# A change to a kernel

A Trainium2 kernel in Tile. Each change is traced through the code before it is run; then its result is given, and at the end why.

## The inputs

From the reference program:

~~~python
D_MODEL = 1024
BATCH = 1
SEQ = 1024
DEPTH = 1
PLE_DIM = 256
A_WIDTH = D_MODEL // 4
A_DK = 64
A_DV = 64
A_HEADS = A_WIDTH // A_DV
A_CHUNK = 16
B_WIDTH = D_MODEL // 4
B_CH = 64
B_GROUPS = B_WIDTH // B_CH
B_CHUNK = 128
C_WIDTH = D_MODEL // 2
C_NOPE = 64
C_ROPE = 32
C_V = 64
C_HEADS = C_WIDTH // C_V
C_Q_RANK = 384
C_KV_RANK = 256
Q_BLOCK = 128
ROPE_THETA = 10000.0
MIX_WIDTH = A_WIDTH + B_WIDTH + C_WIDTH
IN_SIZES = (A_WIDTH, A_WIDTH, A_WIDTH, A_WIDTH, B_WIDTH, B_WIDTH, C_Q_RANK, C_KV_RANK, C_ROPE)
IN_COLS = sum(IN_SIZES)
IN_SPLITS = tuple(int(s) for s in np.cumsum(IN_SIZES)[:-1])
D_FF = int(math.ceil(8 * D_MODEL / 3 / 256)) * 256
LN_EPS = 1e-5
RMS_EPS = 1e-6
DEEPNORM_ALPHA = (2 * DEPTH) ** 0.25
DEEPNORM_BETA = (8 * DEPTH) ** -0.25
kernel_name = "hybrid_hgrn2_sgu_mla_deepnorm"
_first_inputs = setup_inputs
_narrow_inputs = setup_inputs
~~~

The reference program's inputs, by name, type and shape:

~~~text
x: float32 [1, 1024, 1024]
p: float32 [1, 1, 1024, 256]
positions: int32 [1, 1024]
ln_in_g: float32 [1024]
ln_in_b: float32 [1024]
w_in: float32 [1, 1024, 2208]
hgrn_lb_logits: float32 [1, 256]
hgrn_norm_g: float32 [1, 256]
sgu_ln_g: float32 [1, 256]
sgu_ln_b: float32 [1, 256]
sgu_w_s: float32 [1, 4, 128, 128]
sgu_b_s: float32 [1, 4, 128]
mla_q_norm_g: float32 [1, 384]
mla_w_uq: float32 [1, 384, 768]
mla_kv_norm_g: float32 [1, 256]
mla_w_ukv: float32 [1, 256, 1024]
w_out: float32 [1, 1024, 1024]
ln1_g: float32 [1, 1024]
ln1_b: float32 [1, 1024]
w_gate_up: float32 [1, 1024, 5632]
w_down: float32 [1, 2816, 1024]
ple_w_gate: float32 [1, 1024, 1024]
ple_w_proj: float32 [1, 256, 1024]
ln2_g: float32 [1, 1024]
ln2_b: float32 [1, 1024]
~~~

## The kernel

This version passes the check below. Parts that the changes do not touch are left out, as marked.

~~~python
import math
from contextlib import ExitStack
import numpy as np
import concourse.bass as bass
import concourse.tile as tile
from concourse import mybir
F32 = mybir.dt.float32
F32R = mybir.dt.float32r
BF16 = mybir.dt.bfloat16
I32 = mybir.dt.int32
AF = mybir.ActivationFunctionType
ALU = mybir.AluOpType
AX = mybir.AxisListType
P = 128
S = 1024
D = 1024
NT = S // P
NK = D // P
FF = 2816
NF = FF // P
LN_EPS = 1e-5
RMS_EPS = 1e-6
ALPHA = 2.0 ** 0.25
QSCALE = 96.0 ** -0.5
NEG = -1e30
LEVELS = (1, 2, 4, 8, 16, 32, 64)
PARTS = ((0, 3), (3, 6), (6, 9), (9, 12), (12, 15), (15, 18), (18, 22))
INV2PI = 1.0 / (2.0 * math.pi)
PIECES = []
_rest = INV2PI
for _i in range(5):
    _step = 2.0 ** (-14 - 12 * _i)
    _c = round(_rest / _step) * _step
    PIECES.append(_c)
    _rest -= _c
MAG1 = 1.5 * 2.0 ** 35
MAG2 = 1.5 * 2.0 ** 23
def build(tc, A, out):
    nc = tc.nc
    ctx = ExitStack()
    with ctx:
        cp = ctx.enter_context(tc.tile_pool(name="cp", bufs=1))
        mp = ctx.enter_context(tc.tile_pool(name="mp", bufs=1))
        pp = ctx.enter_context(tc.tile_pool(name="pp", bufs=1, space=bass.MemoryType.PSUM))
        dp = ctx.enter_context(tc.tile_pool(name="dp", bufs=1, space=bass.MemoryType.DRAM))
        uid = [0]
        def nm(s):
            uid[0] += 1
            return f"{s}_{uid[0]}"
        def pg(shape=(P, 1024), dt=F32, n="pg"):
            return mp.tile(list(shape), dt, tag="pg", name=nm(n), bufs=8)
        def big(shape, dt=F32, n="big"):
            return mp.tile(list(shape), dt, tag="big", name=nm(n), bufs=4)
        def hslot(shape, dt=F32R, n="hs"):
            return mp.tile(list(shape), dt, tag="hs", name=nm(n), bufs=4)
        def smt(tag, bufs):
            def f(shape, dt=F32, n=tag):
                return mp.tile(list(shape), dt, tag=tag, name=nm(n), bufs=bufs)
            return f
        sm = smt("smM", 2)
        smX = smt("smX", 1)
        smS = smt("smS", 4)
        smH = smt("smH", 3)
        def ld(shape, dt=F32, n="ld"):
            return mp.tile(list(shape), dt, tag="ld", name=nm(n), bufs=2)
        def ti(tag, w=8, bufs=4):
            return mp.tile([P, w], F32, tag="ti" + tag, name=nm("ti" + tag), bufs=bufs)
        def psu(n="u"):
            return pp.tile([P, 1024], F32, tag="u", name=nm(n), bufs=2)
        def psb(n="b"):
            return pp.tile([P, 512], F32, tag="b", name=nm(n), bufs=2)
        def psc(n="c"):
            return pp.tile([P, 512], F32, tag="c", name=nm(n), bufs=1)
        def psd(n="d"):
            return pp.tile([P, 512], F32, tag="d", name=nm(n), bufs=1)
        def dram(shape, n):
            return dp.tile(list(shape), F32, name=nm(n))
        mm = nc.tensor.matmul
        act = nc.scalar.activation
        V = nc.vector
        G = nc.gpsimd
        dma = nc.sync.dma_start
        def sub_lo(eng, lo, src, hi):
            eng.tensor_tensor(out=lo, in0=src, in1=hi, op=ALU.subtract)
        npage = [0]
        def wpage(src, w=1024, gain=None):
            raw = mp.tile([P, 1024], F32, tag="raw", name=nm("raw"), bufs=3)
            dma(out=raw[:, :w], in_=src)
            hi = mp.tile([P, 1024], F32R, tag="W", name=nm("whi"), bufs=10)
            lo = mp.tile([P, 1024], F32R, tag="W", name=nm("wlo"), bufs=10)
            npage[0] += 1
            if gain is None:
                nc.scalar.copy(out=hi[:, :w], in_=raw[:, :w])
                sub_lo(G if npage[0] % 4 == 0 else V, lo[:, :w], raw[:, :w], hi[:, :w])
            else:
                act(out=hi[:, :w], in_=raw[:, :w], func=AF.Copy, scale=gain)
                V.scalar_tensor_tensor(out=lo[:, :w], in0=raw[:, :w], scalar=gain, in1=hi[:, :w],
                                       op0=ALU.mult, op1=ALU.subtract)
            return hi, lo
        def const(name, shape, dt=F32):
            t = cp.tile(list(shape), dt, name=nm(name))
            dma(out=t, in_=A[name])
            return t
        mhalf = cp.tile([P, 8], F32, name="mhalf")
        G.memset(mhalf, -0.5)
        def rstd_of(r, var, eps, mul=1.0):
            G.tensor_scalar(out=r, in0=var, scalar1=mul, scalar2=eps, op0=ALU.mult, op1=ALU.add)
            G.tensor_tensor(out=r, in0=r, in1=mhalf[:, :r.shape[1]], op=ALU.pow)
        def ln_stats(src, width, tag):
            k = width // min(width, 512)
            w = width // k
            st = mp.tile([P, k, 6], F32, tag="bn" + tag, name=nm("bnst"), bufs=1)
            for i in range(k):
                V.bn_stats(out=st[:, i, :], in_=src[:, i * w:(i + 1) * w])
            t = ti(tag)
            V.bn_aggr(out=t[:, 0:2], in_=st)
            rstd_of(t[:, 2:3], t[:, 1:2], LN_EPS)
            return t
        def ln_apply(dst, src, t, g, b, eng=None):
            if eng is not None:
                V.scalar_tensor_tensor(out=t[:, 3:4], in0=t[:, 0:1], scalar=-1.0, in1=t[:, 2:3],
                                       op0=ALU.mult, op1=ALU.mult)
                act(out=dst, in_=src, func=AF.Identity, scale=t[:, 2:3], bias=t[:, 3:4])
                V.tensor_tensor(out=dst, in0=dst, in1=g, op=ALU.mult)
                eng.tensor_tensor(out=dst, in0=dst, in1=b, op=ALU.add)
                return
            V.scalar_tensor_tensor(out=dst, in0=src, scalar=t[:, 0:1], in1=g, op0=ALU.subtract, op1=ALU.mult)
            V.scalar_tensor_tensor(out=dst, in0=dst, scalar=t[:, 2:3], in1=b, op0=ALU.mult, op1=ALU.add)
        def to_hT(src, t, hThi, hTlo):
            ps = psu("hT")
            for k in range(NK):
                nc.tensor.transpose(out=ps[:, k * P:(k + 1) * P], in_=src[:, k * P:(k + 1) * P], identity=ident)
            v = ps.rearrange("p (k n) -> p k n", k=NK)
            c = (t % 4) * P
            dh = hThi[t // 4][:, :, c:c + P]
            nc.scalar.copy(out=dh, in_=v)
            V.tensor_tensor(out=hTlo[t // 4][:, :, c:c + P], in0=v, in1=dh, op=ALU.subtract)
        def new_hT():
            hi = [hslot([P, NK, 512], n="hThi") for _ in range(2)]
            lo = [hslot([P, NK, 512], n="hTlo") for _ in range(2)]
            return hi, lo
        h_d = [dram([P, D], "h_d") for _ in range(NT)]
        pl_d = [dram([P, D], "pl_d") for _ in range(NT)]
        v_d = [dram([P, 2, 256], "v_d") for _ in range(NT // 2)]
        g_d = [dram([P, 2, 256], "g_d") for _ in range(NT // 2)]
        cn_d = [dram([P, 672], "cn_d") for _ in range(NT)]
        mix_d = [dram([4, P, NK, P], "mix_d") for _ in range(2)]
        qn_d = [dram([P, 2, S], "qn_d") for _ in range(4)]
        qr_d = [dram([P, 2, S], "qr_d") for _ in range(2)]
        kn_d = [dram([P, 2, S], "kn_d") for _ in range(4)]
        kr_d = dram([32, 2, S], "kr_d")
        pT = []
        wp = []
        def ple_pair(k):
            hl = big([P, 2, S], F32R, n="pT")
            for pairs, name, hi, lo, eng in ((pT, "pT", hl[:, 0, :], hl[:, 1, :], V),
                                             (wp, "w_pp", pg(dt=F32R, n="wph"), pg(dt=F32R, n="wpl"), G)):
                raw = mp.tile([P, 1024], F32, tag="raw", name=nm("raw"), bufs=3)
                dma(out=raw, in_=A[name][k])
                nc.scalar.copy(out=hi, in_=raw)
                sub_lo(eng, lo, raw, hi)
                pairs.append((hi, lo))
        def x_load(t):
            xt = pg(n="x")
            dma(out=xt, in_=A["x"][t])
            return xt
        xts = [x_load(0)]
        ple_pair(0)
        ple_pair(1)
        lnin = big([P, 2, D], n="lnin")
        dma(out=lnin[:, 0, :], in_=A["lnin"][0:1, :].partition_broadcast(P))
        dma(out=lnin[:, 1, :], in_=A["lnin"][1:2, :].partition_broadcast(P))
        ident = const("ident", [P, P])
        xts.append(x_load(1))
        hThi, hTlo = new_hT()
        def ple(t, hf):
            ps = (psc, psd)[hf]("ple")
            c = slice(hf * 512, hf * 512 + 512)
            tc_ = slice(t * P, (t + 1) * P)
            for k in range(2):
                mm(ps, pT[k][0][:, tc_], wp[k][0][:, c], start=(k == 0), stop=False)
                mm(ps, pT[k][0][:, tc_], wp[k][1][:, c], start=False, stop=False)
                mm(ps, pT[k][1][:, tc_], wp[k][0][:, c], start=False, stop=(k == 1))
            o = smH([P, 512], n="plo")
            nc.scalar.copy(out=o, in_=ps)
            dma(out=pl_d[t][:, c], in_=o)
        def w_in_T(i):
            return wpage(A["w_inT"][i])
        def nat_mm(ps, t, pages, width):
            n = 0
            for (hi, lo, ks) in pages:
                for j, k in enumerate(ks):
                    th = hThi[t // 4][:, k, (t % 4) * P:(t % 4 + 1) * P]
                    tl = hTlo[t // 4][:, k, (t % 4) * P:(t % 4 + 1) * P]
                    wh = hi[:, j * width:(j + 1) * width]
                    wl = lo[:, j * width:(j + 1) * width]
                    mm(ps, th, wh, start=(k == 0), stop=False)
                    mm(ps, th, wl, start=False, stop=False)
                    mm(ps, tl, wh, start=False, stop=(k == NK - 1))
# ... lines 200 to 210 left out
        def x_tile(t):
            xt = xts[t] if t < len(xts) else x_load(t)
            mv = ln_stats(xt, D, "l")
            ln_apply(xt, xt, mv, lnin[:, 0, :], lnin[:, 1, :], V)
            dma(out=h_d[t], in_=xt)
            to_hT(xt, t, hThi, hTlo)
        ai_pages = nat_pages("w_ai", 512, 2)
        norm_g = cp.tile([P, 256], F32, name="norm_g")
        dma(out=norm_g, in_=A["rows256"][0:1, 2, :].partition_broadcast(P))
# ... lines 220 to 232 left out
        dma(out=cmaskf, in_=A["cmask"])
        cmask = cp.tile([P, P], BF16, name="cmask")
        V.tensor_copy(out=cmask, in_=cmaskf)
        identb = cp.tile([P, P], BF16, name="identb")
        V.tensor_copy(out=identb, in_=ident)
        lbt = cp.tile([P, 8], F32, name="lbt")
        dma(out=lbt[:, 0:2], in_=A["lbl"])
        V.tensor_tensor(out=lbt[:, 2:4], in0=lbt[:, 0:2], in1=lbt[:, 0:2], op=ALU.subtract)
        act(out=lbt[:, 2:4], in_=lbt[:, 2:4], func=AF.Exp)
        V.reciprocal(out=lbt[:, 4:6], in_=lbt[:, 2:4])
        V.tensor_tensor(out=lbt[:, 4:6], in0=lbt[:, 4:6], in1=lbt[:, 2:4], op=ALU.mult)
        V.tensor_tensor(out=lbt[:, 6:8], in0=lbt[:, 4:6], in1=lbt[:, 4:6], op=ALU.subtract)
        V.tensor_scalar(out=lbt[:, 2:4], in0=lbt[:, 6:8], scalar1=-1.0, scalar2=1.0, op0=ALU.mult, op1=ALU.add)
        pos_i = const("pos", [P, NT], I32)
        invf = cp.tile([P, 16], F32, name="invf")
        dma(out=invf, in_=A["invf"][0:1, :].partition_broadcast(P))
        posf = cp.tile([P, NT], F32, name="posf")
        V.tensor_copy(out=posf, in_=pos_i)
        NP_ = len(PIECES)
# ... lines 252 to 255 left out
        V.tensor_tensor(out=ang.rearrange("p (t f) -> p t f", f=16),
                        in0=posf[:, :, None].to_broadcast([P, NT, 16]),
                        in1=invf[:, None, :].to_broadcast([P, NT, 16]), op=ALU.mult)
        angr = trg[:, 128:256].bitcast(F32R)
        V.tensor_copy(out=angr, in_=ang)
        V.tensor_tensor(out=ang, in0=ang, in1=angr, op=ALU.subtract)
        U = big([P, 2 * NP_, P], n="U")
# ... lines 263 to 270 left out
        V.tensor_reduce(out=turn, in_=U.rearrange("p i n -> p n i"), axis=AX.X, op=ALU.add)
        tr = trg[:, 384:512]
        V.tensor_scalar(out=tr, in0=turn, scalar1=MAG2, scalar2=MAG2, op0=ALU.add, op1=ALU.subtract)
        V.tensor_tensor(out=turn, in0=turn, in1=tr, op=ALU.subtract)
        V.tensor_scalar(out=turn, in0=turn, scalar1=2.0 * math.pi, scalar2=3.1415925, op0=ALU.mult, op1=ALU.min)
        V.tensor_scalar(out=turn, in0=turn, scalar1=-3.1415925, scalar2=None, op0=ALU.max)
        V.scalar_tensor_tensor(out=tr, in0=turn, scalar=-1.0, in1=turn, op0=ALU.mult, op1=ALU.max)
        V.tensor_scalar(out=tr, in0=tr, scalar1=-1.0, scalar2=math.pi / 2, op0=ALU.mult, op1=ALU.add)
        t3 = turn.rearrange("p (t f) -> p t f", f=16)
        c3 = tr.rearrange("p (t f) -> p t f", f=16)
        c4 = c3[:, :, None, :].to_broadcast([P, NT, 4, 16])
        t4 = t3[:, :, None, :].to_broadcast([P, NT, 4, 16])
# ... lines 283 to 286 left out
        CS = []
        for nmx, src in (("C", C4), ("S", S4)):
# ... lines 289 to 295 left out
        CT, ST = CS
        def T_mm(pss, page):
            hi, lo = page
            for k in range(NK):
                wh = hi[:, k * P:(k + 1) * P]
                wl = lo[:, k * P:(k + 1) * P]
                for hf in range(2):
                    mm(pss[hf], wh, hThi[hf][:, k, :], start=(k == 0), stop=False)
                    mm(pss[hf], wh, hTlo[hf][:, k, :], start=False, stop=False)
                for hf in range(2):
                    mm(pss[hf], wl, hThi[hf][:, k, :], start=False, stop=(k == NK - 1))
# ... lines 307 to 335 left out
        dma(out=mski, in_=A["lmask"])
        masks = cp.tile([P, 64 * len(LEVELS)], mybir.dt.uint8, name="masks")
        V.tensor_copy(out=masks, in_=mski)
# ... lines 339 to 350 left out
        HF = S // 2
        for hf in range(2):
# ... lines 353 to 356 left out
        T = [[Fg[g][:, hf * HF:(hf + 1) * HF] for hf in range(2)] for g in range(2)]
        Tl = [pg(n="Tl") for _ in range(2)]
        Toff = 0
        for li, l in enumerate(LEVELS):
# ... lines 361 to 387 left out
            Toff += n
        def put_mix(src, t, nt, k0, psf, smf):
            w = nt * 256
            ps = psf("mx")
            for j in range(2 * nt):
                nc.tensor.transpose(out=ps[:, j * P:(j + 1) * P], in_=src[:, j * P:(j + 1) * P], identity=ident)
            m = smf([P, 512], n="m")
            nc.scalar.copy(out=m[:, :w], in_=ps[:, :w])
            for j in range(nt):
                dma(out=mix_d[t // 4][t % 4 + j, :, k0:k0 + 2, :],
                    in_=m[:, j * 256:(j + 1) * 256].rearrange("p (k n) -> p k n", k=2))
# ... lines 399 to 437 left out
        dma(out=wsT, in_=A["wsT"])
        sgu_g = sgp[:, 512:768]
        sgu_b = sgp[:, 768:1024]
        dma(out=sgu_g, in_=A["rows256"][0:1, 0, :].partition_broadcast(P))
        dma(out=sgu_b, in_=A["rows256"][0:1, 1, :].partition_broadcast(P))
        triu = sm([P, P], n="triu")
        dma(out=triu, in_=A["triu"])
        G.tensor_tensor(out=wsT, in0=wsT, in1=triu[:, None, :].to_broadcast([P, 4, P]), op=ALU.mult)
# ... lines 446 to 507 left out
        V.tensor_scalar(out=gq, in0=gq, scalar1=QSCALE, scalar2=None, op0=ALU.mult)
# ... lines 509 to 512 left out
        dma(out=perm, in_=A["perm"])
# ... lines 514 to 532 left out
        def cq_of(a, k, c):
            return cqT[k][:, a, c]
        def ck_of(a, k, c):
            return ckT[:, a, k, c]
        def lat_T(pss, pages, col, cT, nk):
            for k in range(nk):
                hi, lo = pages[k]
# ... lines 540 to 547 left out
        def put_T(pss, dst):
            for hf in range(2):
                hl = pg([P, 2, 512], F32R, n="phl")
                nc.scalar.copy(out=hl[:, 0, :], in_=pss[hf])
                V.tensor_tensor(out=hl[:, 1, :], in0=pss[hf], in1=hl[:, 0, :], op=ALU.subtract)
                dma(out=dst[:, :, hf * 512:hf * 512 + 512], in_=hl.bitcast(F32))
# ... lines 554 to 556 left out
        for t in range(NT):
# ... lines 558 to 567 left out
            V.tensor_tensor(out=v4[:, :, 1, :], in0=p3, in1=v4[:, :, 0, :], op=ALU.subtract)
        def rotate(src, n, hf, dst):
            c = slice(hf * 512, hf * 512 + 512)
            a = smS([P, 512], n="ra")
# ... lines 572 to 581 left out
        def qk_load(h):
            qk = hslot([P, 4, S], n="qk")
            r0 = (h % 2) * 64
            r1 = (h % 4) * 32
            dma(out=qk[64:96, 0:2, :].bitcast(F32), in_=qr_d[h // 4][r1:r1 + 32])
            dma(out=qk[0:64, 2:4, :].bitcast(F32), in_=kn_d[h // 2][r0:r0 + 64])
            dma(out=qk[64:96, 2:4, :].bitcast(F32), in_=kr_d)
            dma(out=qk[0:64, 0:2, :].bitcast(F32), in_=qn_d[h // 2][r0:r0 + 64])
            return qk
        def q_rope(j):
            pu = psu("qa")
            pa = [pu[:, 0:512], pu[:, 512:1024]]
            lat_T(pa, uq, 512 + j * P, cq_of, 3)
            for hf in range(2):
                rotate(pa[hf], P, hf, qr_d[j])
        def k_nope(i):
            pss = [psb("kn"), psb("kn")]
            lat_T(pss, ukv, i * P, ck_of, 2)
            put_T(pss, kn_d[i])
        def q_nope(i):
            pu = psu("qn")
            pss = [pu[:, 0:512], pu[:, 512:1024]]
            lat_T(pss, uq, i * P, cq_of, 3)
            put_T(pss, qn_d[i])
# ... lines 606 to 608 left out
        for hf in range(2):
# ... lines 610 to 616 left out
        for h in range(8):
# ... lines 618 to 621 left out
            for ix, i in enumerate((1, 0, 2, 3)):
                PTh = big([P, 8, 256], F32R, n="PTh")
                PTl = big([P, 8, 256], F32R, n="PTl")
                for c in range(2):
# ... lines 626 to 651 left out
                    for j0 in range(0, qb + 1, 4):
                        j1 = min(qb + 1, j0 + 4)
                        npt[0] += 1
                        pt = (psb if npt[0] % 3 else psc)("pt")
                        for j in range(j0, j1):
                            nc.tensor.transpose(out=pt[:, (j - j0) * P:(j - j0 + 1) * P],
                                                in_=pr[:, j * P:(j + 1) * P], identity=ident)
                        w = (j1 - j0) * P
                        src = pt[:, :w].rearrange("p (j n) -> p j n", n=P)
                        dh = PTh[:, j0:j1, c * P:(c + 1) * P]
                        nc.scalar.copy(out=dh, in_=src)
                        V.tensor_tensor(out=PTl[:, j0:j1, c * P:(c + 1) * P], in0=src, in1=dh, op=ALU.subtract)
                if ix % 2 == 0:
                    pa = psd("av")
                co = (i % 2) * 256
                nj = 2 * i + 2
                for j in range(nj):
                    c0 = P if j == nj - 1 else 0
                    vs = V2[j // 4][:, j % 4, h * P:(h + 1) * P]
                    mm(pa[:, co + c0:co + 256], vs, PTh[:, j, c0:], start=(j == 0), stop=False)
                    mm(pa[:, co + c0:co + 256], vs, PTl[:, j, c0:], start=False, stop=(j == nj - 1))
                if ix % 2 == 1:
                    ta = smS([P, 512], n="ta")
                    nc.scalar.copy(out=ta[0:64, :], in_=pa[64:128, :])
                    V.tensor_tensor(out=ta[0:64, :], in0=pa[0:64, :], in1=ta[0:64, :], op=ALU.add)
                    dma(out=mix_d[i // 2][:, r0:r0 + 64, 4 + h // 2, :].rearrange("t r n -> r t n"),
                        in_=ta[0:64, :].rearrange("r (t n) -> r t n", n=P))
        r_t = [pg(n="r") for _ in range(NT)]
        ln1 = None
        for hf in range(2):
            wo = [wpage(A["w_out"][hf * 4 + u]) for u in range(4)]
            if hf == 1:
                ln1 = big([P, 2, D], n="ln1")
                dma(out=ln1[:, 0, :], in_=A["ln1"][0:1, :].partition_broadcast(P))
                dma(out=ln1[:, 1, :], in_=A["ln1"][1:2, :].partition_broadcast(P))
                h1hi, h1lo = new_hT()
            cs = slice(hf * 512, hf * 512 + 512)
            for t in range(NT):
                mx = big([P, 2, NK, P], F32R, n="mixT")
                mr = mx[:, 1].bitcast(F32)
                dma(out=mr, in_=mix_d[t // 4][t % 4])
                nc.scalar.copy(out=mx[:, 0], in_=mr)
                sub_lo(V, mx[:, 1], mr, mx[:, 0])
                hx = ld([P, 512], n="hx")
                dma(out=hx, in_=h_d[t][:, cs])
                ps = psb("op")
                for k in range(NK):
                    wh = wo[k // 2][0][:, (k % 2) * 512:(k % 2) * 512 + 512]
                    wl = wo[k // 2][1][:, (k % 2) * 512:(k % 2) * 512 + 512]
                    mm(ps, mx[:, 0, k, :], wh, start=(k == 0), stop=False)
                    mm(ps, mx[:, 0, k, :], wl, start=False, stop=False)
                    mm(ps, mx[:, 1, k, :], wh, start=False, stop=(k == NK - 1))
                V.scalar_tensor_tensor(out=r_t[t][:, cs], in0=hx, scalar=ALPHA, in1=ps, op0=ALU.mult, op1=ALU.add)
                if hf == 1:
                    mv = ln_stats(r_t[t], D, "l")
                    ln_apply(r_t[t], r_t[t], mv, ln1[:, 0, :], ln1[:, 1, :], G if t < 7 else V)
                    to_hT(r_t[t], t, h1hi, h1lo)
        hThi, hTlo = h1hi, h1lo
        for q in range(4):
            pg_ = [wpage(A["w_pg"][q * 2 + u]) for u in range(2)]
            cs = slice(q * 256, q * 256 + 256)
            for t in range(NT):
                pl = smH([P, 256], n="pl")
                dma(out=pl, in_=pl_d[t][:, cs])
                pgt = psb("pgt")
                nat_mm(pgt[:, :256], t, [(pg_[u][0], pg_[u][1], list(range(4 * u, 4 * u + 4))) for u in range(2)], 256)
                sg = smS([P, 256], n="sg")
                act(out=sg, in_=pgt[:, :256], func=AF.Sigmoid)
                V.tensor_tensor(out=sg, in0=pl, in1=sg, op=ALU.mult)
                V.scalar_tensor_tensor(out=r_t[t][:, cs], in0=r_t[t][:, cs], scalar=ALPHA, in1=sg,
                                       op0=ALU.mult, op1=ALU.add)
        for pi, (f0, f1) in enumerate(PARTS):
            last = pi == len(PARTS) - 1
            acts = []
            for f in range(f0, f1):
                wg = wpage(A["w_gu"][f])
                pgu = psu("gate")
                T_mm([pgu[:, 0:512], pgu[:, 512:1024]], wg)
                wu = wpage(A["w_gu"][NF + f])
                pup = [psb("up"), psb("up")]
                T_mm(pup, wu)
                ac = big([P, 2, S], F32R, n="act")
                for hf in range(2):
                    c = slice(hf * 512, hf * 512 + 512)
                    sl = sm([P, 512], n="sil")
                    act(out=sl, in_=pgu[:, c], func=AF.Silu)
                    V.tensor_tensor(out=sl, in0=pup[hf], in1=sl, op=ALU.mult)
                    nc.scalar.copy(out=ac[:, 0, c], in_=sl)
                    V.tensor_tensor(out=ac[:, 1, c], in0=sl, in1=ac[:, 0, c], op=ALU.subtract)
                acts.append(ac)
            wd = [wpage(A["w_dn"][f]) for f in range(f0, f1)]
            if last:
                ln2 = hslot([P, 2, D], F32, n="ln2")
                dma(out=ln2[:, 0, :], in_=A["ln2"][0:1, :].partition_broadcast(P))
                dma(out=ln2[:, 1, :], in_=A["ln2"][1:2, :].partition_broadcast(P))
            for t in range(NT):
                ps = psu("dn")
                tc_ = slice(t * P, (t + 1) * P)
                nf = f1 - f0
                for k in range(nf):
                    ah, al = acts[k][:, 0, tc_], acts[k][:, 1, tc_]
                    for hf in range(2):
                        c = slice(hf * 512, hf * 512 + 512)
                        mm(ps[:, c], ah, wd[k][0][:, c], start=(k == 0), stop=False)
                        mm(ps[:, c], ah, wd[k][1][:, c], start=False, stop=False)
                    for hf in range(2):
                        c = slice(hf * 512, hf * 512 + 512)
                        mm(ps[:, c], al, wd[k][0][:, c], start=False, stop=(k == nf - 1))
                V.tensor_tensor(out=r_t[t], in0=r_t[t], in1=ps, op=ALU.add)
                if last:
                    mv = ln_stats(r_t[t], D, "l")
                    ln_apply(r_t[t], r_t[t], mv, ln2[:, 0, :], ln2[:, 1, :])
                    dma(out=out[t], in_=r_t[t])
def _layout(inp):
    a = {k: np.asarray(v) for k, v in inp.items()}
    c = np.ascontiguousarray
    f32 = np.float32
    r = {}
    r["x"] = c(a["x"].reshape(NT, P, D))
    r["pT"] = c(a["p"].reshape(S, 256).T.reshape(2, P, S))
    r["pos"] = c(a["positions"].reshape(NT, P).T)
    r["lnin"] = c(np.stack([a["ln_in_g"], a["ln_in_b"]]))
    r["ln1"] = c(np.stack([a["ln1_g"][0], a["ln1_b"][0]]))
    r["ln2"] = c(np.stack([a["ln2_g"][0], a["ln2_b"][0]]))
    r["rows256"] = c(np.stack([a["sgu_ln_g"][0], a["sgu_ln_b"][0], a["hgrn_norm_g"][0]])[None])
    r["lbl"] = c(a["hgrn_lb_logits"][0].reshape(2, P).T)
    w = a["w_in"][0]
    cq, cf, ci, cg, bu, bv, q0, kv0, kr0 = 0, 256, 512, 768, 1024, 1280, 1536, 1920, 2176
    def tpages(m):
        n = m.shape[1] // P
        return c(m.reshape(m.shape[0] // P, P, n, P).transpose(2, 1, 0, 3).reshape(n, P, -1))
    def npages(m, per):
        k, wd = m.shape[0] // P, m.shape[1]
        m = m.reshape(k, P, wd)
        n = -(-k // per)
        o = np.zeros((n, P, per * wd), f32)
        for i in range(n):
            for j in range(per):
                if i * per + j < k:
                    o[i, :, j * wd:(j + 1) * wd] = m[i * per + j]
        return o
    r["w_inT"] = tpages(np.concatenate([w[:, cf:cf + 256], w[:, cq:cq + 256]], 1))
    r["w_ai"] = npages(w[:, ci:ci + 512], 2)
    r["w_b"] = npages(w[:, bu:bu + 512], 2)
    r["w_cq"] = npages(w[:, q0:q0 + 384], 2)
    r["w_ck"] = npages(w[:, kv0:kv0 + 288], 3)
    r["wsT"] = c(a["sgu_w_s"][0].transpose(2, 0, 1))
    r["bsT"] = c(a["sgu_b_s"][0].T)
# ... lines 800 to 803 left out
    rope = uq[:, :, 64:].reshape(384, 256)
    r["w_uq"] = c(np.concatenate([nope, rope], 1).reshape(3, P, 768))
    ukv = a["mla_w_ukv"][0].reshape(256, 8, 128)
    r["w_ukv"] = c(np.concatenate([ukv[:, :, :64].reshape(256, 512), ukv[:, :, 64:].reshape(256, 512)], 1)
                   .reshape(2, P, 1024))
    wo = a["w_out"][0]
    r["w_out"] = np.concatenate([npages(wo[:, :512], 2), npages(wo[:, 512:], 2)], 0)
    wg = a["ple_w_gate"][0]
    r["w_pg"] = np.concatenate([npages(wg[:, i * 256:(i + 1) * 256], 4) for i in range(4)], 0)
    wp = a["ple_w_proj"][0]
    r["w_pp"] = c(wp.reshape(2, P, D))
    r["w_gu"] = tpages(a["w_gate_up"][0])
    r["w_dn"] = c(a["w_down"][0].reshape(NF, P, D))
    r["ident"] = np.eye(P, dtype=f32)
    r["perm"] = c(np.eye(P, dtype=f32)[np.arange(P) ^ 16])
    r["invf"] = (f32(10000.0) ** (-np.arange(0, 32, 2, dtype=f32) / f32(32))).astype(f32)[None]
    s = np.arange(P)
    r["triu"] = (s[:, None] <= s[None, :]).astype(f32)
    r["cmask"] = np.where(s[None, :] <= s[:, None], f32(0), f32(NEG)).astype(f32)
    lm = []
    for l in LEVELS:
        tcol = s.reshape(-1, 2, l)[:, 1, :].reshape(-1)
        blk = tcol // (2 * l)
        ok = (s[:, None] // (2 * l) == blk[None, :]) & ((s[:, None] // l) % 2 == 0)
        lm.append(ok.astype(np.int32))
    r["lmask"] = c(np.concatenate(lm, 1))
    return r
def kernel(**inputs):
    import concourse.bacc as bacc
    from concourse.bass_utils import run_bass_kernel_spmd
    arrays = _layout(inputs)
    nc = bacc.Bacc("TRN2", target_bir_lowering=False, num_devices=1)
    A = {n: nc.dram_tensor(f"in_{n}_dram", v.shape, mybir.dt.from_np(v.dtype), kind="ExternalInput").ap()
         for n, v in arrays.items()}
    out = nc.dram_tensor("out_0_dram", (NT, P, D), F32, kind="ExternalOutput").ap()
# ... lines 839 to 843 left out
~~~

## The check

Each version is built for the chip and then run in the instruction-level simulator with its race detector on. The run must end, and the outputs must be finite and agree with the reference within bounds. A version can fail by a data race, a semaphore race, a deadlock, NaN or inf, wrong values, a read of memory that it has not written, or a refusal by the build. The simulator fills memory that was never written with NaN and refuses most reads of bytes that still belong to an earlier tile. Tile gives a tile its slot at its first write; tiles of one tag take their slots in the order in which the code first writes them, while other ready work may be reordered; a deadlock over slots is found when the kernel is built. The race detector takes semaphore waits and drains, with what follows from them, as order. Queue order serves between TensorE's matmuls and transposes, except in the row-tile case below; on another engine it does not order a compute instruction's write after an earlier compute instruction's read, whatever the distance. It also counts as data races, when nothing orders them, two engines on one PSUM bank and 32-partition quadrant, reads included; two matmuls from different row tiles of one tiling mode into one bank and quadrant; and two Pool instructions in which different Q7 cores both read or both write the same 16 partitions, the cores being counted from each operand's start partition. A wait on an engine's compute instruction covers its earlier compute instructions. Most reads of SBUF or PSUM bytes last written under another tensor's name are refused, padding included.

## Change 1, to the kernel above

~~~diff
--- before.py
+++ after.py
@@ -24,7 +24,6 @@
 QSCALE = 96.0 ** -0.5
 NEG = -1e30
 LEVELS = (1, 2, 4, 8, 16, 32, 64)
-PARTS = ((0, 3), (3, 6), (6, 9), (9, 12), (12, 15), (15, 18), (18, 22))
 INV2PI = 1.0 / (2.0 * math.pi)
 PIECES = []
 _rest = INV2PI
@@ -40,8 +39,10 @@
     ctx = ExitStack()
     with ctx:
         cp = ctx.enter_context(tc.tile_pool(name="cp", bufs=1))
-        mp = ctx.enter_context(tc.tile_pool(name="mp", bufs=1))
-        pp = ctx.enter_context(tc.tile_pool(name="pp", bufs=1, space=bass.MemoryType.PSUM))
+        wpool = ctx.enter_context(tc.tile_pool(name="wpool", bufs=1))
+        front = ExitStack()
+        mp = front.enter_context(tc.tile_pool(name="mp", bufs=1, reuse_waits="tile"))
+        pp = front.enter_context(tc.tile_pool(name="pp", bufs=1, space=bass.MemoryType.PSUM, reuse_waits="tile"))
         dp = ctx.enter_context(tc.tile_pool(name="dp", bufs=1, space=bass.MemoryType.DRAM))
         uid = [0]
         def nm(s):
@@ -64,7 +65,7 @@
         def ld(shape, dt=F32, n="ld"):
             return mp.tile(list(shape), dt, tag="ld", name=nm(n), bufs=2)
         def ti(tag, w=8, bufs=4):
-            return mp.tile([P, w], F32, tag="ti" + tag, name=nm("ti" + tag), bufs=bufs)
+            return cp.tile([P, w], F32, tag="ti" + tag, name=nm("ti" + tag), bufs=bufs)
         def psu(n="u"):
             return pp.tile([P, 1024], F32, tag="u", name=nm(n), bufs=2)
         def psb(n="b"):
@@ -84,10 +85,10 @@
             eng.tensor_tensor(out=lo, in0=src, in1=hi, op=ALU.subtract)
         npage = [0]
         def wpage(src, w=1024, gain=None):
-            raw = mp.tile([P, 1024], F32, tag="raw", name=nm("raw"), bufs=3)
+            raw = wpool.tile([P, 1024], F32, tag="raw", name=nm("raw"), bufs=3)
             dma(out=raw[:, :w], in_=src)
-            hi = mp.tile([P, 1024], F32R, tag="W", name=nm("whi"), bufs=10)
-            lo = mp.tile([P, 1024], F32R, tag="W", name=nm("wlo"), bufs=10)
+            hi = wpool.tile([P, 1024], F32R, tag="W", name=nm("whi"), bufs=10)
+            lo = wpool.tile([P, 1024], F32R, tag="W", name=nm("wlo"), bufs=10)
             npage[0] += 1
             if gain is None:
                 nc.scalar.copy(out=hi[:, :w], in_=raw[:, :w])
@@ -109,7 +110,7 @@
         def ln_stats(src, width, tag):
             k = width // min(width, 512)
             w = width // k
-            st = mp.tile([P, k, 6], F32, tag="bn" + tag, name=nm("bnst"), bufs=1)
+            st = cp.tile([P, k, 6], F32, tag="bn" + tag, name=nm("bnst"), bufs=1)
             for i in range(k):
                 V.bn_stats(out=st[:, i, :], in_=src[:, i * w:(i + 1) * w])
             t = ti(tag)
@@ -155,7 +156,7 @@
             hl = big([P, 2, S], F32R, n="pT")
             for pairs, name, hi, lo, eng in ((pT, "pT", hl[:, 0, :], hl[:, 1, :], V),
                                              (wp, "w_pp", pg(dt=F32R, n="wph"), pg(dt=F32R, n="wpl"), G)):
-                raw = mp.tile([P, 1024], F32, tag="raw", name=nm("raw"), bufs=3)
+                raw = wpool.tile([P, 1024], F32, tag="raw", name=nm("raw"), bufs=3)
                 dma(out=raw, in_=A[name][k])
                 nc.scalar.copy(out=hi, in_=raw)
                 sub_lo(eng, lo, raw, hi)
@@ -676,92 +677,319 @@
                     V.tensor_tensor(out=ta[0:64, :], in0=pa[0:64, :], in1=ta[0:64, :], op=ALU.add)
                     dma(out=mix_d[i // 2][:, r0:r0 + 64, 4 + h // 2, :].rearrange("t r n -> r t n"),
                         in_=ta[0:64, :].rearrange("r (t n) -> r t n", n=P))
-        r_t = [pg(n="r") for _ in range(NT)]
-        ln1 = None
+        front.close()
+        h1_d = [dram([P, D], "h1_d") for _ in range(NT)]
+        hT_d = [dram([P, NK, P], "hT_d") for _ in range(NT)]
+        r_d = [dram([P, D], "r_d") for _ in range(NT)]
+        a_d = [[dram([P, 2, 512], "a_d") for _ in range(7)] for _ in range(NF // 2)]
+        def split(hi, lo, src):
+            nc.scalar.copy(out=hi, in_=src)
+            sub_lo(V, lo, src, hi)
+        mid = ExitStack()
+        hb = mid.enter_context(tc.tile_pool(name="hb", bufs=1, reuse_waits="tile"))
+        pb = mid.enter_context(tc.tile_pool(name="pb", bufs=1, space=bass.MemoryType.PSUM, reuse_waits="tile"))
+        def block(n):
+            return hb.tile([P, 2, 4, 512], F32R, tag="HB", name=nm(n), bufs=4)
+        def ps_(tag, n):
+            return pb.tile([P, 512], F32, tag=tag, name=nm(n), bufs=2)
+        op_ctx = ExitStack()
+        op = op_ctx.enter_context(tc.tile_pool(name="op", bufs=1, reuse_waits="tile"))
+        r_t = [op.tile([P, 512], F32, tag="r0", name=nm("r"), bufs=NT) for _ in range(NT)]
+        HB = None
+        ln1 = op.tile([P, 2, D], F32, tag="ln1", name="ln1t", bufs=1)
+        dma(out=ln1[:, 0, :], in_=A["ln1"][0:1, :].partition_broadcast(P))
+        dma(out=ln1[:, 1, :], in_=A["ln1"][1:2, :].partition_broadcast(P))
         for hf in range(2):
             wo = [wpage(A["w_out"][hf * 4 + u]) for u in range(4)]
             if hf == 1:
-                ln1 = big([P, 2, D], n="ln1")
-                dma(out=ln1[:, 0, :], in_=A["ln1"][0:1, :].partition_broadcast(P))
-                dma(out=ln1[:, 1, :], in_=A["ln1"][1:2, :].partition_broadcast(P))
-                h1hi, h1lo = new_hT()
+                HB = {(i, j): block(f"B{i}{j}") for i in range(2) for j in range(2)}
             cs = slice(hf * 512, hf * 512 + 512)
             for t in range(NT):
-                mx = big([P, 2, NK, P], F32R, n="mixT")
+                mx = op.tile([P, 2, NK, P], F32R, tag="mix", name=nm("mixT"), bufs=2)
                 mr = mx[:, 1].bitcast(F32)
                 dma(out=mr, in_=mix_d[t // 4][t % 4])
                 nc.scalar.copy(out=mx[:, 0], in_=mr)
                 sub_lo(V, mx[:, 1], mr, mx[:, 0])
-                hx = ld([P, 512], n="hx")
+                hx = op.tile([P, 512], F32, tag="hx", name=nm("hx"), bufs=2)
                 dma(out=hx, in_=h_d[t][:, cs])
-                ps = psb("op")
+                ps = ps_("Z", "op")
                 for k in range(NK):
                     wh = wo[k // 2][0][:, (k % 2) * 512:(k % 2) * 512 + 512]
                     wl = wo[k // 2][1][:, (k % 2) * 512:(k % 2) * 512 + 512]
                     mm(ps, mx[:, 0, k, :], wh, start=(k == 0), stop=False)
                     mm(ps, mx[:, 0, k, :], wl, start=False, stop=False)
                     mm(ps, mx[:, 1, k, :], wh, start=False, stop=(k == NK - 1))
-                V.scalar_tensor_tensor(out=r_t[t][:, cs], in0=hx, scalar=ALPHA, in1=ps, op0=ALU.mult, op1=ALU.add)
-                if hf == 1:
-                    mv = ln_stats(r_t[t], D, "l")
-                    ln_apply(r_t[t], r_t[t], mv, ln1[:, 0, :], ln1[:, 1, :], G if t < 7 else V)
-                    to_hT(r_t[t], t, h1hi, h1lo)
-        hThi, hTlo = h1hi, h1lo
-        for q in range(4):
-            pg_ = [wpage(A["w_pg"][q * 2 + u]) for u in range(2)]
-            cs = slice(q * 256, q * 256 + 256)
-            for t in range(NT):
-                pl = smH([P, 256], n="pl")
+                if hf == 0:
+                    V.scalar_tensor_tensor(out=r_t[t], in0=hx, scalar=ALPHA, in1=ps, op0=ALU.mult, op1=ALU.add)
+                    continue
+                h1 = op.tile([P, D], F32, tag="h1", name=nm("h1"), bufs=2)
+                nc.gpsimd.tensor_copy(out=h1[:, 0:512], in_=r_t[t])
+                V.scalar_tensor_tensor(out=h1[:, cs], in0=hx, scalar=ALPHA, in1=ps, op0=ALU.mult, op1=ALU.add)
+                mv = ln_stats(h1, D, "l")
+                ln_apply(h1, h1, mv, ln1[:, 0, :], ln1[:, 1, :], G if t < 7 else V)
+                dma(out=h1_d[t], in_=h1)
+                pt = pb.tile([P, 1024], F32, tag="T", name=nm("hT"), bufs=1)
+                for k in range(NK):
+                    nc.tensor.transpose(out=pt[:, k * P:(k + 1) * P], in_=h1[:, k * P:(k + 1) * P], identity=ident)
+                pv = pt.rearrange("p (k n) -> p k n", k=NK)
+                raw = op.tile([P, NK, P], F32, tag="hTr", name=nm("hTr"), bufs=2)
+                nc.scalar.copy(out=raw, in_=pv)
+                dma(out=hT_d[t], in_=raw)
+                c = slice((t % 4) * P, (t % 4 + 1) * P)
+                for i in range(2):
+                    ks = slice(4 * i, 4 * i + 4)
+                    split(HB[i, t // 4][:, 0, :, c], HB[i, t // 4][:, 1, :, c], raw[:, ks, :])
+        op_ctx.close()
+        gu_ctx = ExitStack()
+        gu = gu_ctx.enter_context(tc.tile_pool(name="gu", bufs=1, reuse_waits="tile"))
+        def t2(tag, bufs, n=None):
+            return gu.tile([P, 512], F32, tag=tag, name=nm(n or tag), bufs=bufs)
+        TB = {}
+        def sums_of_h(c4, todo):
+            c = slice(c4 * P, (c4 + 1) * P)
+            ra = gu.tile([P, NK, P], F32, tag="act", name=nm("ra"), bufs=3)
+            dma(out=ra, in_=hT_d[c4])
+            rb = gu.tile([P, NK, P], F32, tag="act", name=nm("rb"), bufs=3)
+            dma(out=rb, in_=hT_d[4 + c4])
+            t1 = t2("S", 3, "t1").rearrange("p (k n) -> p k n", n=P)
+            G.tensor_tensor(out=t1, in0=rb[:, 0:4], in1=ra[:, 0:4], op=ALU.subtract)
+            split(TB[1][:, 0, :, c], TB[1][:, 1, :, c], t1)
+            s2 = t2("S", 3, "t2").rearrange("p (k n) -> p k n", n=P)
+            G.tensor_tensor(out=s2, in0=rb[:, 4:8], in1=t1, op=ALU.subtract)
+            split(TB[2][:, 0, :, c], TB[2][:, 1, :, c], s2)
+            t4 = t2("S", 3, "t4").rearrange("p (k n) -> p k n", n=P)
+            G.tensor_tensor(out=t4, in0=ra[:, 4:8], in1=s2, op=ALU.subtract)
+            split(TB[4][:, 0, :, c], TB[4][:, 1, :, c], t4)
+        def sum3_of_h(c4):
+            c = slice(c4 * P, (c4 + 1) * P)
+            rb = gu.tile([P, NK, P], F32, tag="act", name=nm("rb"), bufs=3)
+            dma(out=rb, in_=hT_d[4 + c4])
+            t3 = t2("S", 3, "t3").rearrange("p (k n) -> p k n", n=P)
+            G.tensor_tensor(out=t3, in0=rb[:, 4:8], in1=rb[:, 0:4], op=ALU.subtract)
+            split(TB[3][:, 0, :, c], TB[3][:, 1, :, c], t3)
+        for i in (1, 2, 4):
+            TB[i] = gu.tile([P, 2, 4, 512], F32R, tag="TB", name=nm(f"T{i}"), bufs=3)
+        n = 0
+        for hf in range(2):
+            wq = [wpage(A["w_pg"][hf * 4 + u]) for u in range(4)]
+            cs = slice(hf * 512, hf * 512 + 512)
+            for t in (4, 5, 6, 7, 0, 1, 2, 3):
+                pl = t2("cp", 3, "pl")
                 dma(out=pl, in_=pl_d[t][:, cs])
-                pgt = psb("pgt")
-                nat_mm(pgt[:, :256], t, [(pg_[u][0], pg_[u][1], list(range(4 * u, 4 * u + 4))) for u in range(2)], 256)
-                sg = smS([P, 256], n="sg")
-                act(out=sg, in_=pgt[:, :256], func=AF.Sigmoid)
+                hx = t2("g", 2, "hx")
+                dma(out=hx, in_=h1_d[t][:, cs])
+                ps = ps_("Z", "pgt")
+                c = slice((t % 4) * P, (t % 4 + 1) * P)
+                for k in range(NK):
+                    b = HB[k // 4, t // 4]
+                    wh = wq[k // 2][0][:, (k % 2) * 512:(k % 2) * 512 + 512]
+                    wl = wq[k // 2][1][:, (k % 2) * 512:(k % 2) * 512 + 512]
+                    mm(ps, b[:, 0, k % 4, c], wh, start=(k == 0), stop=False)
+                    mm(ps, b[:, 0, k % 4, c], wl, start=False, stop=False)
+                    mm(ps, b[:, 1, k % 4, c], wh, start=False, stop=(k == NK - 1))
+                sg = t2("q", 2, "sg")
+                act(out=sg, in_=ps, func=AF.Sigmoid)
                 V.tensor_tensor(out=sg, in0=pl, in1=sg, op=ALU.mult)
-                V.scalar_tensor_tensor(out=r_t[t][:, cs], in0=r_t[t][:, cs], scalar=ALPHA, in1=sg,
-                                       op0=ALU.mult, op1=ALU.add)
-        for pi, (f0, f1) in enumerate(PARTS):
-            last = pi == len(PARTS) - 1
-            acts = []
-            for f in range(f0, f1):
-                wg = wpage(A["w_gu"][f])
-                pgu = psu("gate")
-                T_mm([pgu[:, 0:512], pgu[:, 512:1024]], wg)
-                wu = wpage(A["w_gu"][NF + f])
-                pup = [psb("up"), psb("up")]
-                T_mm(pup, wu)
-                ac = big([P, 2, S], F32R, n="act")
-                for hf in range(2):
-                    c = slice(hf * 512, hf * 512 + 512)
-                    sl = sm([P, 512], n="sil")
-                    act(out=sl, in_=pgu[:, c], func=AF.Silu)
-                    V.tensor_tensor(out=sl, in0=pup[hf], in1=sl, op=ALU.mult)
-                    nc.scalar.copy(out=ac[:, 0, c], in_=sl)
-                    V.tensor_tensor(out=ac[:, 1, c], in0=sl, in1=ac[:, 0, c], op=ALU.subtract)
-                acts.append(ac)
-            wd = [wpage(A["w_dn"][f]) for f in range(f0, f1)]
+                V.scalar_tensor_tensor(out=sg, in0=hx, scalar=ALPHA, in1=sg, op0=ALU.mult, op1=ALU.add)
+                dma(out=r_d[t][:, cs], in_=sg)
+                n += 1
+                if n % 3 == 0 and n <= 12:
+                    sums_of_h(n // 3 - 1, None)
+        TB[3] = block("T3")
+        for c4 in range(4):
+            sum3_of_h(c4)
+        HOP = {1: HB[0, 0], 2: HB[1, 0], 3: HB[1, 1], 4: TB[4], 5: TB[1], 6: TB[2], 7: TB[3]}
+        def wpair(src, pool=None, tag="W", bufs=10):
+            w = (pool or wpool).tile([P, 2, 512], F32R, tag=tag, name=nm("wp"), bufs=bufs)
+            split(w[:, 0, :], w[:, 1, :], src)
+            return w
+        def block_sums(a11, a12, a21, a22, sign, new):
+            s1 = new("s1")
+            s2 = new("s2")
+            s3 = new("s3")
+            s4 = new("s4")
+            if sign > 0:
+                G.tensor_tensor(out=s1, in0=a21, in1=a22, op=ALU.add)
+                G.tensor_tensor(out=s2, in0=s1, in1=a11, op=ALU.subtract)
+                G.tensor_tensor(out=s3, in0=a11, in1=a21, op=ALU.subtract)
+                G.tensor_tensor(out=s4, in0=a12, in1=s2, op=ALU.subtract)
+                return {1: a11, 2: a12, 7: s3, 6: s2, 4: a22, 5: s1, 3: s4}
+            G.tensor_tensor(out=s1, in0=a12, in1=a11, op=ALU.subtract)
+            G.tensor_tensor(out=s2, in0=a22, in1=s1, op=ALU.subtract)
+            G.tensor_tensor(out=s3, in0=a22, in1=a12, op=ALU.subtract)
+            G.tensor_tensor(out=s4, in0=a21, in1=s2, op=ALU.subtract)
+            return {1: a11, 2: a21, 7: s3, 6: s2, 4: s4, 5: s1, 3: a22}
+        ORDER = (1, 2, 7, 6, 4, 5, 3)
+        BANK = {1: "Y", 6: "Y", 5: "Y", 3: "Y", 2: "Z", 7: "W", 4: "W"}
+        OPENS = (1, 2, 7)
+        class Group:
+            def __init__(self, f):
+                pages = []
+                for src in (A["w_gu"][f], A["w_gu"][NF + f]):
+                    raw = wpool.tile([P, 1024], F32, tag="raw", name=nm("raw"), bufs=3)
+                    dma(out=raw, in_=src)
+                    pages.append(raw)
+                g, u = pages
+                ops = block_sums(g[:, :512], g[:, 512:], u[:, :512], u[:, 512:], 1, lambda n: t2("S", 3, n))
+                self.w = {m: wpair(ops[m]) for m in ORDER}
+                self.ps = {}
+                self.x = gu.tile([P, 1024], F32, tag="act", name=nm("x"), bufs=3)
+            def product(self, m):
+                bank = BANK[m]
+                if m in OPENS:
+                    self.ps[bank] = ps_(bank, bank)
+                o = self.ps[bank]
+                w, b = self.w[m], HOP[m]
+                for k in range(4):
+                    ks = slice(k * P, (k + 1) * P)
+                    mm(o, w[:, 0, ks], b[:, 0, k, :], start=(m in OPENS and k == 0), stop=False, skip_group_check=True)
+                    mm(o, w[:, 0, ks], b[:, 1, k, :], start=False, stop=False, skip_group_check=True)
+                    mm(o, w[:, 1, ks], b[:, 0, k, :], start=False, stop=(k == 3), skip_group_check=True)
+                x = self.x
+                if m in (1, 7, 6):
+                    c = t2("cp", 3)
+                    nc.scalar.copy(out=c, in_=o)
+                    setattr(self, f"c{m}", c)
+                elif m == 2:
+                    self.g0 = t2("g", 2)
+                    V.tensor_tensor(out=self.g0, in0=o, in1=self.c1, op=ALU.add)
+                    act(out=self.g0, in_=self.g0, func=AF.Silu)
+                elif m == 4:
+                    V.tensor_tensor(out=x[:, :512], in0=o, in1=self.c6, op=ALU.add)
+                    V.tensor_tensor(out=x[:, :512], in0=x[:, :512], in1=self.g0, op=ALU.mult)
+                elif m == 5:
+                    V.tensor_tensor(out=x[:, 512:], in0=o, in1=self.c7, op=ALU.add)
+                elif m == 3:
+                    g1 = t2("g", 2)
+                    act(out=g1, in_=o, func=AF.Silu)
+                    V.tensor_tensor(out=x[:, 512:], in0=x[:, 512:], in1=g1, op=ALU.mult)
+        def down_operands(j, x0, x1):
+            def put(m, src):
+                st = gu.tile([P, 2, 512], F32R, tag="st", name=nm("st"), bufs=2)
+                split(st[:, 0, :], st[:, 1, :], src)
+                dma(out=a_d[j][m - 1], in_=st.bitcast(F32))
+            a11, a21, a12, a22 = x0[:, :512], x0[:, 512:], x1[:, :512], x1[:, 512:]
+            s1 = t2("q", 2, "s1")
+            G.tensor_tensor(out=s1, in0=a21, in1=a22, op=ALU.add)
+            put(4, a22)
+            s2 = t2("q", 2, "s2")
+            G.tensor_tensor(out=s2, in0=s1, in1=a11, op=ALU.subtract)
+            put(5, s1)
+            put(6, s2)
+            s4 = t2("q", 2, "s4")
+            G.tensor_tensor(out=s4, in0=a12, in1=s2, op=ALU.subtract)
+            put(2, a12)
+            put(3, s4)
+            s3 = t2("q", 2, "s3")
+            G.tensor_tensor(out=s3, in0=a11, in1=a21, op=ALU.subtract)
+            put(1, a11)
+            put(7, s3)
+        prev = None
+        done = []
+        def finish(g):
+            g.product(3)
+            done.append(g.x)
+            if len(done) % 2 == 0:
+                j = len(done) // 2 - 1
+                down_operands(j, done[2 * j], done[2 * j + 1])
+        for f in range(NF):
+            g = Group(f)
+            g.product(1)
+            if prev is not None:
+                finish(prev)
+            for m in ORDER[1:-1]:
+                g.product(m)
+            prev = g
+        finish(prev)
+        gu_ctx.close()
+        mid.close()
+        dn_ctx = ExitStack()
+        dn = dn_ctx.enter_context(tc.tile_pool(name="dn", bufs=1, reuse_waits="tile"))
+        pd = dn_ctx.enter_context(tc.tile_pool(name="pd", bufs=1, space=bass.MemoryType.PSUM, reuse_waits="tile"))
+        DBUFS = {"Y": 4, "Z": 2, "W": 2}
+        r_t = [None] * NT
+        nw = [0]
+        def d2(tag, bufs, n=None):
+            return dn.tile([P, 512], F32, tag=tag, name=nm(n or tag), bufs=bufs)
+        class Down:
+            def __init__(self, i, at, bt):
+                self.i, self.at, self.bt, self.ps = i, at, bt, {}
+                for t in (i, i + 4):
+                    if r_t[t] is None:
+                        r_t[t] = dn.tile([P, D], F32, tag="r", name=nm("r"), bufs=NT)
+                        dma(out=r_t[t], in_=r_d[t])
+            def product(self, m):
+                bank = BANK[m]
+                if m in OPENS:
+                    self.ps[bank] = pd.tile([P, 512], F32, tag=bank, name=nm("d" + bank), bufs=DBUFS[bank])
+                o = self.ps[bank]
+                cs = slice(self.i * P, (self.i + 1) * P)
+                n = len(self.at)
+                for k in range(n):
+                    a, b = self.at[k][m], self.bt[k][m]
+                    mm(o, a[:, 0, cs], b[:, 0, :], start=(m in OPENS and k == 0), stop=False, skip_group_check=True)
+                    mm(o, a[:, 0, cs], b[:, 1, :], start=False, stop=False, skip_group_check=True)
+                    mm(o, a[:, 1, cs], b[:, 0, :], start=False, stop=(k == n - 1), skip_group_check=True)
+                r0, r1 = r_t[self.i], r_t[self.i + 4]
+                r = {1: r0[:, :512], 2: r0[:, :512], 7: r1[:, 512:], 6: r1[:, :512], 4: r1[:, :512],
+                     5: r1[:, 512:], 3: r0[:, 512:]}[m]
+                if m in (1, 7, 6):
+                    c = d2("cp", 6)
+                    nc.scalar.copy(out=c, in_=o)
+                    G.tensor_tensor(out=r, in0=r, in1=c, op=ALU.add)
+                else:
+                    V.tensor_tensor(out=r, in0=r, in1=o, op=ALU.add)
+        pending = []
+        def close_pair(pair, last):
+            for d in pair:
+                d.product(3)
             if last:
-                ln2 = hslot([P, 2, D], F32, n="ln2")
-                dma(out=ln2[:, 0, :], in_=A["ln2"][0:1, :].partition_broadcast(P))
-                dma(out=ln2[:, 1, :], in_=A["ln2"][1:2, :].partition_broadcast(P))
-            for t in range(NT):
-                ps = psu("dn")
-                tc_ = slice(t * P, (t + 1) * P)
-                nf = f1 - f0
-                for k in range(nf):
-                    ah, al = acts[k][:, 0, tc_], acts[k][:, 1, tc_]
-                    for hf in range(2):
-                        c = slice(hf * 512, hf * 512 + 512)
-                        mm(ps[:, c], ah, wd[k][0][:, c], start=(k == 0), stop=False)
-                        mm(ps[:, c], ah, wd[k][1][:, c], start=False, stop=False)
-                    for hf in range(2):
-                        c = slice(hf * 512, hf * 512 + 512)
-                        mm(ps[:, c], al, wd[k][0][:, c], start=False, stop=(k == nf - 1))
-                V.tensor_tensor(out=r_t[t], in0=r_t[t], in1=ps, op=ALU.add)
-                if last:
-                    mv = ln_stats(r_t[t], D, "l")
-                    ln_apply(r_t[t], r_t[t], mv, ln2[:, 0, :], ln2[:, 1, :])
-                    dma(out=out[t], in_=r_t[t])
+                for d in pair:
+                    for t in (d.i, d.i + 4):
+                        mv = ln_stats(r_t[t], D, "l")
+                        ln_apply(r_t[t], r_t[t], mv, ln2[0], ln2[1])
+                        dma(out=out[t], in_=r_t[t])
+        chunks = [(0, 1), (2, 3), (4, 5), (6, 7), (8, 9), (10,)]
+        ln2 = None
+        for ci, js in enumerate(chunks):
+            last = ci == len(chunks) - 1
+            at, bt = [], []
+            for j in js:
+                raws = []
+                for f in (2 * j, 2 * j + 1):
+                    raw = wpool.tile([P, 1024], F32, tag="raw", name=nm("raw"), bufs=3)
+                    dma(out=raw, in_=A["w_dn"][f])
+                    raws.append(raw)
+                w0, w1 = raws
+                ops = block_sums(w0[:, :512], w0[:, 512:], w1[:, :512], w1[:, 512:], -1, lambda n: d2("S", 4, n))
+                b = {}
+                for m in ORDER:
+                    nw[0] += 1
+                    b[m] = wpair(ops[m]) if nw[0] % 17 < 10 else wpair(ops[m], dn, "WC", 7)
+                bt.append(b)
+                a = {}
+                for m in ORDER:
+                    a[m] = dn.tile([P, 2, 512], F32R, tag="A", name=nm("A"), bufs=17)
+                    dma(out=a[m].bitcast(F32), in_=a_d[j][m - 1])
+                at.append(a)
+            if last:
+                ln2 = []
+                for u in range(2):
+                    raw = wpool.tile([P, 1024], F32, tag="raw", name=nm("ln2"), bufs=3)
+                    dma(out=raw, in_=A["ln2"][u:u + 1, :].partition_broadcast(P))
+                    ln2.append(raw)
+            for p in range(2):
+                pair = [Down(2 * p + q, at, bt) for q in range(2)]
+                for d in pair:
+                    d.product(1)
+                if pending:
+                    close_pair(*pending.pop())
+                for m in ORDER[1:-1]:
+                    for d in pair:
+                        d.product(m)
+                pending.append((pair, last))
+        close_pair(*pending.pop())
+        dn_ctx.close()
 def _layout(inp):
     a = {k: np.asarray(v) for k, v in inp.items()}
     c = np.ascontiguousarray
@@ -809,7 +1037,7 @@
     wo = a["w_out"][0]
     r["w_out"] = np.concatenate([npages(wo[:, :512], 2), npages(wo[:, 512:], 2)], 0)
     wg = a["ple_w_gate"][0]
-    r["w_pg"] = np.concatenate([npages(wg[:, i * 256:(i + 1) * 256], 4) for i in range(4)], 0)
+    r["w_pg"] = np.concatenate([npages(wg[:, :512], 2), npages(wg[:, 512:], 2)], 0)
     wp = a["ple_w_proj"][0]
     r["w_pp"] = c(wp.reshape(2, P, D))
     r["w_gu"] = tpages(a["w_gate_up"][0])
~~~

### Trace

1. The diff, hunk by hunk.
- `PARTS` is removed.
- New SBUF pool `wpool`; `mp` and `pp` move into `front`.
- `ti*` and `bn*` tags move to `cp`; `raw` (3 slots) and `W` (10 slots) move to `wpool`.
- After `front.close()`: DRAM tiles `h1_d`, `hT_d`, `r_d`, `a_d`; pools `hb` (`HB` 4), `pb` (PSUM `Z`, `T`, `Y`, `W`), `op`, `gu`, then `dn` and `pd`. Gate/up and down become seven-product block multiplies.
- `w_pg` is repacked as 8 pages of two 512-wide k-blocks.
- The bodies of `nat_pages`, `hgrn_out`, `sgu`, `lat_T` and `rotate` are partly left out.

2. Pool nesting. `dp` opens after `mp` and `pp` but outlives `front.close()`. It is the only DRAM pool, and the SBUF and PSUM pools close in stack order. The Trainium skill does not say whether the order is checked across spaces.

3. PSUM space. `pb` holds Z 2 + T 2 + Y 2 + W 2 = 8 banks. `pd` holds 4 + 2 + 2 = 8 banks. Both fit, since `pp` and `pb` are closed before their successors open.

4. SBUF per partition. `wpool` is 12 + 40 = 52 KiB and `hb` is 4 × 16 = 64 KiB.
- op phase: r0 16, ln1 8, mix 16, hx 4, h1 8, hTr 8 = 60, total 176 KiB.
- gu phase: TB 49152, act 12288, S 6144, cp 6144, g 4096, q 4096, st 8192 = 90112 B. With 53248 and 65536 this gives 208896 B.
- dn phase: r 32768, A 69632, WC 28672, cp 12288, S 8192 = 151552 B, plus 53248 = 204800 B.
- The Trainium skill, "SBUF — State Buffer", gives about 208 KiB usable, so about 3,900 B remain for `cp` in the gu phase.
- Printed `cp` tiles: ident 512, norm_g 1024, cmask 256, identb 256, masks 448, invf 64, four tiles of 32, `til` 128, `bnl` 64, about 2880 B. Others are not printed, so the total cannot be formed.
- Cross-check: the passing `mp` holds pg 32, big ≥40 (`U` is 5120 B, tiles are 8 KiB, so 32), hs 64, raw 12, W 40, sm* 20, ld 4. That is 204 KiB, the same figure as the gu phase, plus `ti`/`bn`, which now sit in `cp`. The peak is unchanged.

5. Slots in the gate phase. Is `TB[3] = block("T3")` able to get a fifth `HB` slot? `HOP` uses HB[0,0], HB[1,0] and HB[1,1]. HB[0,1] is last read at hf=1 for t=4..7, so it is released. `sum3_of_h` reads from `hT_d`, not from HB. `sums_of_h` runs at n=3, 6, 9, 12, which gives c4=0..3, so every column of TB[1], TB[2] and TB[4] is written. `ra` and `rb` take 2 of 3 `act` slots, and t1, s2, t4 take 3 of 3 `S` slots.

6. Slots in `Group`.
- `S` has 3 slots for s1..s4, so s4 needs the slot of s1. s1 is released after `wpair(ops[5])`, which comes before `wpair(ops[3])` and does not depend on s4.
- `W` has 10 slots. Group(f) writes 7 pairs while prev's w[3] is live, which makes 8.
- `act`: at f=2, x0 and x1 are live until `down_operands(0)`. That runs inside `finish(prev)`, before x2 is first written in product 4. At most 3 are live.
- `cp`: c1, c7, c6, and the next c1 after c1 was read in product 2.
- `g`: g0 dies in product 4.
- `q` has 2 slots: s4 waits for s1 (read by s2 and `put(5)`), s3 waits for s2 (read by `put(6)` and s4). All those readers are written earlier.

7. PSUM accumulation. Bank Y opens with `start` at m=1, then takes 6, 5 and 3 without `start`. The Trainium skill, "PSUM — Partial Sum Buffer", says the written bits stay set after a last matmul and that a synchronised mid-group read is allowed. Each `Y` tile is a whole bank. Group f+1 opens the second Y slot while prev's product 3 is pending, so 2 suffice. In `pd`, a pair plus a pending pair needs 4 Y slots, and `DBUFS` gives 4. Tile orders `nc.scalar.copy(out=c, in_=o)` against the next matmuls on the same tile. No GpSimd line takes `o`; it adds the SBUF copy `c`.

8. Gate/up algebra. A = [[g_lo, g_hi], [u_lo, u_hi]], B = HB[k-half, token-half].
- T1 = B12−B11 (`rb[0:4]-ra[0:4]`), T2 = B22−T1, T3 = B22−B12, and `t4 = ra[4:8]-s2` = B21−T2.
- P1 = A11B11, P2 = A12B21, P3 = S4B22, P5 = S1T1, P6 = S2T2, P7 = S3T3, P4' = A22(B21−T2).
- g0 = P1+P2 = C11.
- `x[:, :512]` = (P7+P4') + (P1+P6) = C21.
- `x[:, 512:]` = (P1+P6+P5) + c7, where c7 was copied before product 4, so this is C22.
- Y after m=3 is P1+P6+P5+P3 = C12, the gate for tokens 512 and up.
All four blocks match.

9. Down algebra. a11 = x0[:, :512] (tokens low, f=2j), a12 = x1[:, :512], a21 = x0[:, 512:]. The sign −1 branch pairs 2:a21, 3:a22, 4:s4 correctly.
- `r0[:, :512]` gets P1 and P2.
- `r1[:, :512]` gets P1+P6 and P7+P4.
- `r1[:, 512:]` gets P7 and P1+P6+P5.
- `r0[:, 512:]` gets the full Y.
`a_d` has 11 rows, and `chunks` cover j=0..10. `r_d` is written in both halves before it is loaded.

10. Slots in the down phase. Is there a cycle across chunks?
- `A` has 17 slots and a chunk takes 14. Chunk 1's product 1 needs its tiles 1 (j=2) and 8 (j=3), so 8 slots. Of chunk 0, only the two a[3] tiles wait on the pending close, which leaves 15 free or freeable slots. All 14 fit.
- Weights: nw 1–9 go to W, 10–16 to WC, 17–26 to W, 27–28 to WC. Chunk 0's b[3] tiles are nw 7 (W) and 14 (WC).
- Chunk 1 needs nw 15 and 22 for product 1. W then holds 7 and 17–22, which is 7 of 10.
- nw 26 would be the eleventh live W tile (7, 17–26), so it waits for the release of nw 7. That release follows `close_pair` product 3, which the code writes after product 1. nw 26 is m=4 of j=3.

11. Does the wait at nw 26 block product 1? On ScalarE, in code order, the split of nw 26 precedes product 1's `nc.scalar.copy(out=c, in_=o)`. Product 3's matmuls write the pending Y tiles, whose reads at m=5 are already written earlier, so they need nothing behind nw 26. They release nw 7 without ScalarE or VectorE work, and Tile reorders ready work while a tile waits for its slot. On the Pool side, s4 of j=3 has its own slot among 4.
- Later boundaries: b[3] falls at nw 21 and 28, then 35 and 42, 49 and 56, 63 and 70. With 17 slots in total and 14 + 2 needed, the W or WC overflow again hits late tiles that wait only on product 3.
- Chunk 2 (29–42): W holds 21, 34–42, which is 10; WC holds 28, 29–33.
- Chunk 3 (43–56): W holds 35, 42, 43, 51–56, which is 9; WC holds 44–50, which is 7.
- Chunk 4 (57–70): W holds 56, 57–60, 68–70; WC holds 49 and 61–67, which is 8, so nw 67 (m=6) waits. Product 1 needs nw 57 and 64, and both fit.
No cycle forms.

12. `ln2` takes 2 `raw` slots after the last `w_dn` pages are released, and no later `raw` tile is written. `mr` is split in place, with the same access pattern for input and output.

13. Weighing. No certain fault was found. The algebra closes, and the extra rounding of fp32 sums with hi/lo splits is small. The remaining risks are SBUF space at 204 KiB plus `cp`, the close order of `dp`, and the slot wait at nw 26. The riskiest new access is the mid-group copy out of Y, closed by Tile's ordering on one whole-bank tile and by `start=(m in OPENS and k == 0)`. The forecast is a pass.

Verdict before the run: it passes the check (chance of passing: 66 in 100).

### Result

The version passed the check.

## Why change 1 passed

A near version deadlocked:

~~~text
DeadlockException: Deadlock detected!
Tile s3_1425_7112 (needed by I-7116, InstTensorTensor from kernel.py::814) is waiting for a slot of tag 'q' of pool 'gu' (bufs=2); all of that tag's slots are held by s1_1423_7110, s2_1424_7111.
Tile x_1452_7251 (needed by I-7339, InstTensorTensor from kernel.py::858) is waiting for a slot of tag 'act' of pool 'gu' (bufs=3); all of that tag's slots are held by x_1376_6822, x_1397_6943, x_1419_7079.
Tile cp_1492_7483 (needed by I-7484, InstTensorCopy from kernel.py::851) is waiting for a slot of tag 'cp' of pool 'gu' (bufs=3); all of that tag's slots are held by cp_1459_7311, cp_1460_7325, cp_1476_7401.
[cut]
~~~

From that version to this one:

~~~diff
--- before.py
+++ after.py
@@ -865,9 +865,24 @@
                     V.tensor_tensor(out=x[:, 512:], in0=x[:, 512:], in1=g1, op=ALU.mult)
         def down_operands(j, x0, x1):
-            ops = block_sums(x0[:, :512], x1[:, :512], x0[:, 512:], x1[:, 512:], 1, lambda n: t2("q", 2, n))
-            for m in ORDER:
+            def put(m, src):
                 st = gu.tile([P, 2, 512], F32R, tag="st", name=nm("st"), bufs=2)
-                split(st[:, 0, :], st[:, 1, :], ops[m])
+                split(st[:, 0, :], st[:, 1, :], src)
                 dma(out=a_d[j][m - 1], in_=st.bitcast(F32))
+            a11, a21, a12, a22 = x0[:, :512], x0[:, 512:], x1[:, :512], x1[:, 512:]
+            s1 = t2("q", 2, "s1")
+            G.tensor_tensor(out=s1, in0=a21, in1=a22, op=ALU.add)
+            put(4, a22)
+            s2 = t2("q", 2, "s2")
+            G.tensor_tensor(out=s2, in0=s1, in1=a11, op=ALU.subtract)
+            put(5, s1)
+            put(6, s2)
+            s4 = t2("q", 2, "s4")
+            G.tensor_tensor(out=s4, in0=a12, in1=s2, op=ALU.subtract)
+            put(2, a12)
+            put(3, s4)
+            s3 = t2("q", 2, "s3")
+            G.tensor_tensor(out=s3, in0=a11, in1=a21, op=ALU.subtract)
+            put(1, a11)
+            put(7, s3)
         prev = None
         done = []
~~~

The tightest place is tag `q` in `down_operands`: 2 slots for four sums, feeding `st`, also 2 slots, first written in code order. The near version called `block_sums`, which writes s1, s2, s3, s4 in that order, and then filled `st` in `ORDER = (1, 2, 7, 6, 4, 5, 3)`. Its message shows `s3_1425_7112` waiting for a `q` slot held by `s1_1423_7110` and `s2_1424_7111`. s2 is read by s4, which comes after s3. s1 is read by the `st` tile of m=5, which comes after the `st` tile of m=7, and that one needs s3. Neither slot can be freed. The waits on `act` and `cp` likely follow from this stall.

This version moves the readers ahead. `put(5, s1)` and `put(6, s2)` come before `s4 = t2("q", 2, "s4")`, so s4 takes the slot of s1. The readers of s2, `put(6, s2)` and the sum s4, come before `s3 = t2("q", 2, "s3")`, so s3 takes the slot of s2. s3 reads only a11 and a21.

The rule comes from the check's text and the message: a new tile needs a slot whose readers and writers can all run without it. `Group` keeps `block_sums` with `t2("S", 3, n)`. There s4 waits only for s3 or s1, whose `wpair` tiles come before m=3. Behaviour on the chip: not run.

The trace in hindsight. Step 6 decided it: the `q` bullet names the slot chain that the near version broke. False steps:
- Step 4, "big ≥40": the printed tiles need 4 slots of 8 KiB, which is 32, as the same bracket ends and as the sum of 204 uses.
- Step 6, "s4 needs the slot of s1": it can also take the slot of s3, which `wpair(ops[7])` frees earlier.
- Step 11, "the W or WC overflow again hits late tiles": by the step's own counts, which are right, chunks 2 and 3 fit and only chunk 4 overflows.
- Step 12, "after the last `w_dn` pages are released": with 3 `raw` slots, the two `ln2` tiles need only one of the last two pages released.

None of these slips touches the verdict. The result settles the close order of `dp`, SBUF space and the nw 26 wait. Step 4 could form no space total, since some `cp` tiles are left out.

To carry over. When several intermediates share a tag with fewer slots than tiles, list for each new tile which earlier tile must be released. Check that none of that tile's readers or writers needs the new tile, or comes in its own tag's write order after a tile that needs it.
